# A change to a kernel

A Trainium2 kernel in Tile for eight cores. Each change is traced through the code before it is run; then its result is given, and at the end why.

## The inputs

From the reference program:

~~~python
D_MODEL = 1024
BATCH = 1
SEQ = 256
DEPTH = 1
HEAD_DIM = 64
MOBA_HEADS = 8
SB_HEADS = 8
MOBA_WIDTH = MOBA_HEADS * HEAD_DIM
SB_WIDTH = SB_HEADS * HEAD_DIM
MOBA_BLOCK = 256
MOBA_TOPK = 3
MOBA_Q_CHUNK = 16
SB_Q_BLOCK = 128
MEM_TOKENS = 256
X_HEADS = 4
X_HEAD_DIM = 128
X_WIDTH = X_HEADS * X_HEAD_DIM
D_FF = 4 * D_MODEL
IN_COLS = 3 * MOBA_WIDTH + 3 * SB_WIDTH + 2 * D_MODEL
RMS_EPS = 1e-6
NEG = -1e30
kernel_name = "hybrid_moba_stickbreak_gated_block"
_drawn_inputs = setup_float32
def setup_float32(seed: int = 0) -> dict:
    key = jax.random.key(0)
    ks = jax.random.split(key, 20)
    def w(k, shape, fan_in):
        return jax.random.normal(k, shape, jnp.float32) * (fan_in ** -0.5)
    def gain(k, shape):
        return 1.0 + 0.02 * jax.random.normal(k, shape, jnp.float32)
    L = DEPTH
    return {
        "x": jax.random.normal(ks[0], (BATCH, SEQ, D_MODEL), jnp.float32),
        "mem": jax.random.normal(ks[1], (BATCH, MEM_TOKENS, D_MODEL), jnp.float32),
        "g_mix": gain(ks[2], (L, D_MODEL)),
        "w_in": w(ks[3], (L, D_MODEL, IN_COLS), D_MODEL),
        "w_br_moba": w(ks[4], (L, MOBA_WIDTH, D_MODEL), MOBA_WIDTH),
        "w_br_sb": w(ks[5], (L, SB_WIDTH, D_MODEL), SB_WIDTH),
        "w_out": w(ks[6], (L, D_MODEL, D_MODEL), D_MODEL),
        "g_cross": gain(ks[7], (L, D_MODEL)),
        "g_mem": gain(ks[8], (L, D_MODEL)),
        "w_xq": w(ks[9], (L, D_MODEL, X_WIDTH), D_MODEL),
        "w_xkv": w(ks[10], (L, D_MODEL, 2 * X_WIDTH), D_MODEL),
        "w_xo": w(ks[11], (L, X_WIDTH, D_MODEL), X_WIDTH),
        "g_mlp": gain(ks[12], (L, D_MODEL)),
        "w_up": w(ks[13], (L, D_MODEL, D_FF), D_MODEL),
        "w_down": w(ks[14], (L, D_FF, D_MODEL), D_FF),
        "g_final": gain(ks[15], (D_MODEL,)),
    }
def setup_float32(seed=0):
    import zlib
    import numpy as np
    out = dict(_drawn_inputs(seed))
    spreads = {}
    factors = {'g_mix': 5.273, 'g_cross': 8.0, 'g_mem': 8.0, 'g_mlp': 9.989, 'g_final': 8.056}
    for name, (base, spread) in spreads.items():
        noise = np.random.default_rng([zlib.crc32(name.encode()), seed]).standard_normal(out[name].shape)
        drawn = base * np.exp(spread * noise) if base else spread * noise
        out[name] = __import__('jax').numpy.asarray(drawn.astype(out[name].dtype))
    for name, factor in factors.items():
        out[name] = (out[name] * factor).astype(out[name].dtype)
    return out
def setup_inputs():
    return {k: jnp.asarray(v).astype(jnp.bfloat16) for k, v in setup_float32(0).items()}
~~~

## The kernel

This version passes the check below.

~~~python
from concourse import mybir, bass
from concourse import masks
from concourse.libnrt import PhysicalAddress, get_dma_mask_from_physical, logical_to_physical_core_id
BF = mybir.dt.bfloat16
F16 = mybir.dt.float16
F32 = mybir.dt.float32
ACT = mybir.ActivationFunctionType
OP = mybir.AluOpType
AX = mybir.AxisListType
ALL8 = ("core_a", "core_b", "hbm")
GROUPS = [list(range(8))]
EPS = 1e-6
def input_shard_spec():
    return {
        "w_br_moba": (None, None, ALL8),
        "w_br_sb": (None, None, ALL8),
        "w_out": (None, ALL8, None),
        "w_xkv": (None, None, ALL8),
        "w_up": (None, None, ALL8),
        "w_down": (None, ALL8, None),
    }
def kernel(tc, ins, outs):
    nc = tc.nc
    out = outs[0]
    x_d, mem_d, w_in = ins["x"][0], ins["mem"][0], ins["w_in"][0]
    w_qkv = w_in[:, 0:3072].rearrange("(p k) (t j h c) -> p k t j h c", k=8, t=2, j=3, h=8)
    w_gate = w_in[:, 3072:5120].rearrange("(p k) (t s c) -> p k t s c", k=8, t=2, s=8)
    with tc.manual_schedule(), tc.sbuf_pool(name="sb", bufs=1) as sb, tc.psum_pool(name="ps", bufs=7) as psp, tc.psum_pool(name="pw", bufs=1) as pwp:
        def T(name, shape, dt):
            return sb.tile(shape, dt, name=name)
        def PS(name, shape, dt=F32):
            return psp.tile(shape, dt, name=name, tag="ps")
        e0 = T("e0", [128, 8, 256], F16)
        e1 = [T("e1a", [128, 8, 128], F16), T("e1b", [128, 8, 128], F16)]
        e2 = [T("e2a", [128, 8, 128], F16), T("e2b", [128, 8, 128], F16)]
        e4 = [T("e4a", [128, 8, 64], BF), T("e4b", [128, 8, 64], BF), T("e4c", [128, 8, 128], BF)]
        pieces = [(0, (0, 1, 2, 3)), (1, (0, 1, 2, 3)), (0, (4, 5, 6, 7)), (1, (4, 5, 6)), (1, (7,))]
        e5 = [T("e5" + "abcde"[n], [128, 8, 16 * len(cbs)], BF) for n, (h, cbs) in enumerate(pieces)]
        e6 = e0[:].bitcast(BF)
        shared = [t[:] for t in [e0] + e1 + e2 + e4 + e5]
        with tc.collective(replica_groups=GROUPS, shared_outs=shared, sems=15) as cc:
            sem = cc.sems
            def gather(i, dst, src):
                n = cc.remote_dma_broadcast_einops(dst[:], src, remote_sem=sem[i], repeat="R p f -> S p R f")
                cc.wait_inc(sem[i], n, acquire=[dst[:]])
            def alltoall(i, dst, src):
                n = cc.remote_dma_broadcast_einops(dst[:], src, remote_sem=sem[i], rearrange="R p S f -> S p R f")
                cc.wait_inc(sem[i], n, acquire=[dst[:]])
            def after(dma, inst):
                tc.add_manual_dep(dma.ins, inst.ins.name, mybir.DependencyInfo(mybir.DependencyClass.Sync, mybir.DependencyReason.DATA))
            x_t = T("x_t", [128, 2, 1024], BF)
            xv = x_d.rearrange("(t p) d -> p t d", p=128)
            pid_s = nc.sync.partition_id()
            nc.scalar.dma_start(out=x_t[:, 0], in_=xv[:, 0])
            nc.scalar.dma_start(out=x_t[:, 1], in_=xv[:, 1])
            gmix = T("gmix", [128, 8], BF)
            nc.scalar.dma_start(out=gmix[:], in_=ins["g_mix"][0].rearrange("(p k) -> p k", k=8))
            nc.scalar.preload_act_table_set("natural_log_exp_and_others")
            wqk = [None, None]
            for t in (1, 0):
                wqk[t] = T("wqk%d" % t, [128, 8, 2, 64], BF)
                for j in range(2):
                    nc.sync.dma_start(out=wqk[t][:, :, j], in_=w_qkv[:, :, t, j, bass.ds(pid_s, 1), :].rearrange("p k a c -> p k (a c)"))
            wv = T("wv", [128, 8, 2, 64], BF)
            for t in (1, 0):
                nc.sync.dma_start(out=wv[:, :, t], in_=w_qkv[:, :, t, 2, bass.ds(pid_s, 1), :].rearrange("p k a c -> p k (a c)"))
            wg = T("wg", [128, 8, 2, 128], BF)
            for t in range(2):
                nc.sync.dma_start(out=wg[:, :, t], in_=w_gate[:, :, t, bass.ds(pid_s, 1), :].rearrange("p k a c -> p k (a c)"))
            mem_t = T("mem_t", [128, 2, 1024], BF)
            nc.sync.dma_start(out=mem_t[:, 0], in_=mem_d[0:128, :])
            nc.sync.dma_start(out=mem_t[:, 1], in_=mem_d[128:256, :])
            wbr = T("wbr", [128, 8, 128], BF)
            nc.sync.dma_start(out=wbr[0:64], in_=ins["w_br_moba"][0].rearrange("(s d) c -> d s c", d=64))
            nc.sync.dma_start(out=wbr[64:128], in_=ins["w_br_sb"][0].rearrange("(s d) c -> d s c", d=64))
            gmem = T("gmem", [128, 8], BF)
            nc.sync.dma_start(out=gmem[:], in_=ins["g_mem"][0].rearrange("(p k) -> p k", k=8))
            glr = T("glr", [24, 128], BF)
            nc.sync.dma_start(out=glr[0:8], in_=ins["g_cross"][0].rearrange("(k p) -> k p", p=128))
            nc.sync.dma_start(out=glr[8:16], in_=ins["g_mlp"][0].rearrange("(k p) -> k p", p=128))
            nc.sync.dma_start(out=glr[16:24], in_=ins["g_final"][0:1024].rearrange("(k p) -> k p", p=128))
            wo = T("wo", [128, 1024], BF)
            nc.sync.dma_start(out=wo[:, 0:256], in_=ins["w_out"][0][:, 0:256])
            nones = T("nones", [128, 128], BF)
            nc.vector.memset(nones[:], -1.0)
            wz = T("wz", [128, 512], BF)
            nc.vector.memset(wz[:], 0.0)
            idb = T("idb", [128, 128], BF)
            masks.make_identity(nc, idb[:])
            id2 = T("id2", [128, 2, 256], BF)
            nc.vector.memset(id2[:], 0.0)
            ones_m = T("ones_m", [128, 128], BF)
            nc.vector.memset(ones_m[:], 1.0 / 1024)
            ones_h = T("ones_h", [128, 128], F16)
            nc.vector.memset(ones_h[:], 1.0)
            one = T("one", [1, 1], F32)
            nc.vector.memset(one[:], 1.0)
            epst = T("epst", [128, 1], F32)
            nc.vector.memset(epst[:], EPS)
            ngm = T("ngm", [128, 128], BF)
            nc.vector.memset(ngm[:], 0.0)
            slopes = T("slopes", [128, 8], F32)
            for h in range(8):
                nc.vector.memset(slopes[:, h:h + 1], 2.0 ** (-(h + 1)))
            nsuf = T("nsuf", [128, 128], BF)
            nc.gpsimd.affine_select(out=nsuf[:], in_=nones[:], pattern=[[-1, 128]], compare_op=OP.is_ge, fill=0.0, base=0, channel_multiplier=1)
            nc.gpsimd.affine_select(out=ngm[:], in_=ngm[:], pattern=[[1, 128]], compare_op=OP.is_gt, fill=-1e30, base=0, channel_multiplier=-1)
            ali = T("ali", [128, 384], F32)
            nc.gpsimd.iota(ali[:, 0:128], pattern=[[1, 128]], base=0, channel_multiplier=-1, allow_small_or_imprecise_dtypes=True)
            nc.gpsimd.iota(ali[:, 128:384], pattern=[[1, 256]], base=-128, channel_multiplier=-1, allow_small_or_imprecise_dtypes=True)
            nc.gpsimd.affine_select(out=ali[:, 0:128], in_=ali[:, 0:128], pattern=[[-1, 128]], compare_op=OP.is_ge, fill=-1e32, base=0, channel_multiplier=1)
            nc.gpsimd.affine_select(out=ali[:, 128:384], in_=ali[:, 128:384], pattern=[[-1, 256]], compare_op=OP.is_ge, fill=-1e32, base=128, channel_multiplier=1)
            pid_p = nc.gpsimd.partition_id()
            gmem_f = T("gmem_f", [128, 8], F32)
            slope = T("slope", [128, 1], F32)
            nc.gpsimd.tensor_copy(slope[:], slopes[:, bass.ds(pid_p, 1)])
            ali_b = T("ali_b", [128, 384], BF)
            nc.gpsimd.tensor_scalar(ali_b[:], ali[:], slope[:], None, op0=OP.mult)
            sel = T("sel", [128, 2, 32], BF)
            nc.gpsimd.tensor_copy(id2[:, 0, 0:128], idb[:])
            nc.gpsimd.tensor_copy(id2[:, 1, 128:256], idb[:])
            nc.gpsimd.tensor_copy(sel[:], id2[:, :, bass.ds(pid_p * 32, 32)])
            warm = pwp.tile([128, 512], F32, name="warm", tag="pw")
            def keep_warm(n):
                for _ in range(n):
                    nc.tensor.matmul(warm[:], nones[:], wz[:], start=True, stop=True)
            keep_warm(5)
            idf = T("idf", [128, 128], F32)
            nc.vector.tensor_copy(idf[:], idb[:])
            idh = T("idh", [128, 128], F16)
            nc.vector.tensor_copy(idh[:], idb[:])
            gmix_f = T("gmix_f", [128, 8], F32)
            junk = T("junk", [128, 1024], F32)
            xss = T("xss", [128, 2], F32)
            rstd = T("rstd", [128, 2], F32)
            junk2 = T("junk2", [128, 1024], BF)
            nc.vector.scalar_tensor_tensor(junk2[:], x_t[:, 0], 1.0 / 1024, x_t[:, 0], OP.mult, OP.mult, accum_out=xss[:, 0:1])
            nc.vector.tensor_copy(gmix_f[:], gmix[:])
            nc.scalar.activation(junk[:], x_t[:, 1], ACT.Square, scale=1.0 / 32, accum_out=xss[:, 1:2])
            xg = T("xg", [128, 8, 256], F16)
            pts = [PS("pt", [128, 2, 256], BF) for _ in range(4)]
            for t in range(2):
                for k in range(8):
                    nc.tensor.transpose(pts[k // 2][:, k % 2, t * 128:t * 128 + 128], x_t[:, t, k::8], idb[:])
            def evac_x(k):
                if k >= 6:
                    nc.scalar.activation(xg[:, k], pts[k // 2][:, k % 2], ACT.Copy, scale=gmix_f[:, k:k + 1])
                else:
                    nc.vector.tensor_scalar(xg[:, k], pts[k // 2][:, k % 2], gmix_f[:, k:k + 1], None, op0=OP.mult)
            nc.scalar.activation(rstd[:], xss[:], ACT.Ln, bias=epst[:])
            nc.scalar.activation(rstd[:], rstd[:], ACT.Exp, scale=-0.5)
            for k in (0, 1, 2, 3, 6, 7):
                evac_x(k)
            for k in (4, 5):
                evac_x(k)
            keep_warm(1)
            zps = PS("zps", [128, 384])
            nc.tensor.matmul(zps[:, 0:128], idb[:], ngm[:], start=True, stop=True)
            nc.tensor.matmul(zps[:, 256:384], idb[:], ngm[:], start=False, stop=True, skip_group_check=True)
            rps = PS("rps", [128, 256])
            qkp = {}
            def qk_mm(t, ks, first):
                for k in ks:
                    nc.tensor.matmul(qkp[t][:], wqk[t][:, k].rearrange("p j c -> p (j c)"), xg[:, k], start=(first and k == ks[0]), stop=(k == 5))
            qkp[1] = PS("qkp", [128, 256])
            qk_mm(1, (0, 1, 2), True)
            for t in range(2):
                nc.tensor.matmul(rps[:, t * 128:t * 128 + 128], rstd[:, t:t + 1].to_broadcast([128, 128]), idf[:], start=True, stop=True)
            qk_mm(1, (3, 6, 7, 4, 5), False)
            rbc = T("rbc", [128, 256], F32)
            nc.scalar.copy(rbc[:], rps[:])
            qTs = [T("qTa", [128, 256], F32), T("qTb", [128, 256], F16)]
            kTs = [T("kTa", [128, 256], F32), T("kTb", [128, 256], F16)]
            for t in (1, 0):
                if t == 0:
                    qkp[t] = PS("qkp", [128, 256])
                    qk_mm(0, (0, 1, 2, 3, 6, 7, 4, 5), True)
                r0 = 64 * t
                nc.vector.scalar_tensor_tensor(qTs[t][r0:r0 + 64], qkp[t][0:64], 0.125, rbc[0:64], OP.mult, OP.mult)
                nc.vector.tensor_tensor(kTs[t][r0:r0 + 64], qkp[t][64:128], rbc[64:128], op=OP.mult)
            sps = [PS("sps", [128, 128]), PS("sps", [128, 256])]
            nc.tensor.matmul(sps[1][:], idb[:], ali_b[:, 128:384], start=True, stop=True)
            nc.tensor.matmul(sps[0][:], idb[:], ali_b[:, 0:128], start=True, stop=True)
            nc.tensor.matmul(zps[:, 0:256], kTs[1][64:128, 0:128], qTs[1][64:128, :], start=False, stop=True, skip_group_check=True)
            nc.tensor.matmul(zps[:, 256:384], kTs[1][64:128, 128:256], qTs[1][64:128, 128:256], start=False, stop=True, skip_group_check=True)
            vps = [PS("vps", [128, 128]) for _ in range(2)]
            def v_mm(t):
                for k in range(8):
                    nc.tensor.matmul(vps[t][:], xg[:, k, t * 128:t * 128 + 128], wv[:, k].rearrange("p t c -> p (t c)"), start=(k == 0), stop=(k == 7))
            v_mm(0)
            nc.tensor.matmul(sps[1][:], qTs[0][0:64, 128:256], kTs[0][0:64, :], start=False, stop=True, skip_group_check=True)
            nc.tensor.matmul(sps[0][:], qTs[0][0:64, 0:128], kTs[0][0:64, 0:128], start=False, stop=True, skip_group_check=True)
            az = T("az", [128, 384], F32)
            l_t = T("l_t", [128, 384], F16)
            r_hi = T("r_hi", [128, 384], BF)
            r_lo = T("r_lo", [128, 384], BF)
            nmx = T("nmx", [128, 2], F32)
            prc = T("prc", [128, 2], F32)
            psum_ = T("psum_", [128, 2], F32)
            p_t = T("p_t", [128, 384], F16)
            a_t = T("a_t", [128, 384], F16)
            v_t = T("v_t", [128, 2, 128], F16)
            tsl = (slice(0, 128), slice(128, 384))
            def suffix(lh, lo, rh):
                nc.tensor.matmul(zps[:, 0:384], lh[:], rh[:], start=False, stop=True, skip_group_check=True)
                nc.tensor.matmul(zps[:, 128:256], lo[:], rh[:, 256:384], start=False, stop=True, skip_group_check=True)
            def gate_mm(t, ks):
                for k in ks:
                    nc.tensor.matmul(gps[t][:], wg[:, k, t], xg[:, k], start=(k == 0), stop=(k == 7))
            r_f = T("r_f", [128, 384], F32)
            nc.scalar.activation(az[:], zps[:], ACT.Abs)
            nc.vector.tensor_scalar(r_f[:], zps[:], 0.0, None, op0=OP.max)
            nc.scalar.activation(az[:], az[:], ACT.Exp, scale=-1.0)
            nc.scalar.activation(l_t[:], az[:], ACT.Ln, bias=1.0)
            nc.vector.tensor_copy(r_hi[:], r_f[:])
            for t in (1, 0):
                nc.vector.tensor_reduce(nmx[:, t:t + 1], sps[t][:], axis=AX.X, op=OP.max, negate=True)
            nc.vector.tensor_tensor(r_lo[:], r_f[:], r_hi[:], op=OP.subtract)
            gps = [PS("gps", [128, 256]), PS("gps", [128, 256])]
            v_mm(1)
            suffix(nsuf, nones, r_hi)
            suffix(nsuf, nones, l_t)
            suffix(nsuf, nones, r_lo)
            nc.scalar.activation(v_t[:, 0], vps[0][:], ACT.Copy, scale=rstd[:, 0:1])
            for t in (1, 0):
                nc.scalar.activation(p_t[:, tsl[t]], sps[t][:], ACT.Exp, bias=nmx[:, t:t + 1], accum_out=psum_[:, t:t + 1])
                nc.vector.reciprocal(prc[:, t:t + 1], psum_[:, t:t + 1])
                nc.vector.tensor_scalar(p_t[:, tsl[t]], p_t[:, tsl[t]], prc[:, t:t + 1], None, op0=OP.mult)
            nc.scalar.activation(v_t[:, 1], vps[1][:], ACT.Copy, scale=rstd[:, 1:2])
            nc.scalar.activation(a_t[:], zps[:], ACT.Exp)
            mss = T("mss", [128, 3], F32)
            nc.scalar.activation(junk[:], mem_t[:, 0], ACT.Square, accum_out=mss[:, 0:1])
            nc.scalar.preload_act_table_set("sigmoid_and_others")
            ptp = [PS("ptp", [128, 128], F16), PS("ptp", [128, 256], F16)]
            pT = T("pT", [128, 384], F16)
            for i in range(2):
                nc.tensor.transpose(ptp[1][:, 128 * i:128 * i + 128], p_t[:, 128 + 128 * i:256 + 128 * i], idh[:])
            nc.vector.tensor_copy(pT[:, 128:384], ptp[1][:])
            gate_mm(0, range(0, 4))
            nc.tensor.transpose(ptp[0][:], p_t[:, 0:128], idh[:])
            nc.vector.tensor_copy(pT[:, 0:128], ptp[0][:])
            gate_mm(0, range(4, 6))
            gt = T("gt", [128, 2, 256], F32)
            def gate_act(t):
                nc.vector.tensor_tensor(gt[:, t], gps[t][:], rbc[:], op=OP.mult)
                nc.scalar.activation(gt[:, t], gt[:, t], ACT.Sigmoid)
            ops = [PS("ops", [128, 128]) for _ in range(2)]
            o_t = [T("o_ta", [128, 128], F16), T("o_tb", [128, 128], F16)]
            for h in range(2):
                for r0, src in ((64, a_t), (0, pT)):
                    nc.tensor.matmul(ops[h][r0:r0 + 64, :], v_t[:, 0, r0:r0 + 64], src[:, 128 * h:128 * h + 128], start=True, stop=(h == 0), tile_position=(0, r0))
                    if h == 1:
                        nc.tensor.matmul(ops[h][r0:r0 + 64, :], v_t[:, 1, r0:r0 + 64], src[:, 256:384], start=False, stop=True, tile_position=(0, r0))
                i_o = nc.vector.tensor_copy(o_t[h][:], ops[h][:])
                gather(1 + h, e1[h], o_t[h][:])
            nc.gpsimd.tensor_copy(gmem_f[:], gmem[:])
            after(nc.sync.dma_start(out=wo[:, 256:1024], in_=ins["w_out"][0][:, 256:1024]), i_o)
            wxkv = T("wxkv", [128, 8, 128], BF)
            nc.sync.dma_start(out=wxkv[:], in_=ins["w_xkv"][0].rearrange("(p k) c -> p k c", k=8))
            wxq = T("wxq", [128, 8, 512], BF)
            wxq_d = ins["w_xq"][0].rearrange("(k p) c -> p k c", p=128)
            for ks in (slice(0, 2), slice(2, 4), slice(4, 6)):
                nc.sync.dma_start(out=wxq[:, ks], in_=wxq_d[:, ks])
            mrs = T("mrs", [128, 2], F32)
            mg = T("mg", [128, 8, 256], F16)
            mps = [None] * 4
            gate_mm(0, range(6, 8))
            def mem_sq(h):
                hs = slice(512 * h, 512 * h + 512)
                nc.vector.scalar_tensor_tensor(junk2[:, hs], mem_t[:, 1, hs], 1.0, mem_t[:, 1, hs], OP.mult, OP.mult, accum_out=mss[:, 1 + h:2 + h])
            gate_act(0)
            mem_sq(0)
            gate_mm(1, range(8))
            def mem_tr(i):
                if i == 0:
                    mps[i] = pwp.tile([128, 2, 256], BF, name="mps_w", tag="pw")
                else:
                    mps[i] = PS("mps", [128, 2, 256], BF)
                for k in range(2):
                    for u in range(2):
                        nc.tensor.transpose(mps[i][:, k, u * 128:u * 128 + 128], mem_t[:, u, 2 * i + k::8], idb[:])
            mem_tr(0)
            glp = PS("glp", [128, 24], BF)
            nc.tensor.transpose(glp[:], glr[:], idb[0:24, 0:24])
            gl = T("gl", [128, 24], BF)
            def evac_mem(k, eng):
                if eng is nc.vector:
                    nc.vector.tensor_scalar(mg[:, k], mps[k // 2][:, k % 2], gmem_f[:, k:k + 1], None, op0=OP.mult)
                else:
                    nc.scalar.activation(mg[:, k], mps[k // 2][:, k % 2], ACT.Copy, scale=gmem_f[:, k:k + 1])
            gate_act(1)
            nc.scalar.preload_act_table_set("natural_log_exp_and_others")
            nc.vector.tensor_copy(gl[:], glp[:])
            mem_sq(1)
            nc.vector.tensor_tensor(mss[:, 1:2], mss[:, 1:2], mss[:, 2:3], op=OP.add)
            nc.scalar.activation(mrs[:], mss[:, 0:2], ACT.Ln, scale=1.0 / 1024, bias=epst[:])
            nc.scalar.activation(mrs[:], mrs[:], ACT.Exp, scale=-0.5)
            mrs_h = T("mrs_h", [128, 2], F16)
            mrs_l = T("mrs_l", [128, 2], F16)
            m0 = T("m0", [128, 256], F16)
            m1 = T("m1", [128, 256], F16)
            m_t = T("m_t", [128, 256], F16)
            for h in range(2):
                yps = [PS("yps", [128, 128]) for t in range(2)]
                for s in range(8):
                    for t in range(2):
                        nc.tensor.matmul(yps[t][:], wbr[64 * t:64 * t + 64, s], e1[h][64 * t:64 * t + 64, s], start=(s == 0), stop=(s == 7), tile_position=(64 * t, 0))
                ts = slice(128 * h, 128 * h + 128)
                nc.vector.tensor_tensor(m0[:, ts], yps[0][:], gt[:, 0, ts], op=OP.mult)
                nc.vector.tensor_tensor(m1[:, ts], yps[1][:], gt[:, 1, ts], op=OP.mult)
                nc.vector.tensor_tensor(m_t[:, ts], m0[:, ts], m1[:, ts], op=OP.add)
            mem_tr(1)
            nc.vector.tensor_copy(mrs_h[:], mrs[:])
            nc.vector.tensor_tensor(mrs_l[:], mrs[:], mrs_h[:], op=OP.subtract)
            evac_mem(0, nc.vector)
            xp = [T("xpa", [128, 8, 4, 32], F16), T("xpb", [128, 8, 4, 32], F16)]
            wps = {}
            for h in range(2):
                for j in range(2):
                    wps[h, j] = PS("wp_", [128, 4, 128])
                    for c in range(4):
                        cb = 4 * j + c
                        nc.tensor.matmul(wps[h, j][:, c], wo[:, 128 * cb:128 * cb + 128], m_t[:, 128 * h:128 * h + 128], start=True, stop=True)
            def evac_w(copy, h, j):
                return copy(xp[j][:, 4 * h:4 * h + 4].rearrange("p s c t -> p c s t"), wps[h, j][:].rearrange("p c (s t) -> p c s t", s=4))
            for h in range(2):
                evac_w(nc.scalar.copy, h, 0)
                i_xp = evac_w(nc.vector.tensor_copy, h, 1)
            for j in range(2):
                alltoall(3 + j, e2[j], xp[j][:].rearrange("p s c t -> p s (c t)"))
            mem_tr(2)
            mem_tr(3)
            for k in (3, 2, 4, 5):
                evac_mem(k, nc.scalar)
            for k in (1, 6, 7):
                evac_mem(k, nc.vector)
            kvps = PS("kvps", [128, 256])
            def kv_mm(ks):
                for k in ks:
                    nc.tensor.matmul(kvps[:], wxkv[:, k], mg[:, k], start=(k == 0), stop=(k == 5))
            mrp = PS("mrp", [128, 256])
            for u in range(2):
                for v, m in enumerate((mrs_h, mrs_l)):
                    nc.tensor.matmul(mrp[:, u * 128:u * 128 + 128], m[:, u:u + 1].to_broadcast([128, 128]), idh[:], start=(v == 0), stop=(v == 1))
            mrbc = T("mrbc", [128, 256], F32)
            nc.scalar.copy(mrbc[:], mrp[:])
            after(nc.sync.dma_start(out=wxq[:, 6:8], in_=wxq_d[:, 6:8]), i_xp)
            xt = [PS("xta", [128, 4, 32]), PS("xtb", [128, 4, 32])]
            x1g = T("x1g", [128, 8, 32], F16)
            sq = T("sq", [128, 8, 32], BF)
            for h in range(2):
                for c in range(4):
                    cb = 4 * h + c
                    for u in range(2):
                        nc.tensor.matmul(xt[h][:, c], x_t[:, u, 128 * cb:128 * cb + 128], sel[:, u], start=(c == 0 and u == 0), stop=True, skip_group_check=True)
            kv_mm((0, 3, 1, 2, 4, 6, 7, 5))
            kv_t = T("kv_t", [128, 256], F16)
            def x1_half(h):
                for r in range(8):
                    nc.tensor.matmul(xt[h][:].rearrange("p c t -> p (c t)"), idh[:], e2[h][:, r], start=False, stop=True, skip_group_check=True)
                hs = slice(4 * h, 4 * h + 4)
                if h == 1:
                    nc.scalar.activation(sq[:, hs], xt[h][:], ACT.Square)
                nc.vector.tensor_tensor(x1g[:, hs], xt[h][:], gl[:, hs].unsqueeze(2).to_broadcast([128, 4, 32]), op=OP.mult)
                if h == 0:
                    nc.scalar.activation(sq[:, hs], xt[h][:], ACT.Square)
            i_kv = nc.vector.tensor_tensor(kv_t[:], kvps[:], mrbc[:], op=OP.mult)
            gather(0, e0, kv_t[:])
            x1_half(0)
            x1_half(1)
            wxo = T("wxo", [128, 4, 1024], BF)
            wxo_d = ins["w_xo"][0].rearrange("(k p) c -> p k c", p=128)
            for i in range(4):
                d = nc.sync.dma_start(out=wxo[:, :, 256 * i:256 * i + 256], in_=wxo_d[:, :, 256 * i:256 * i + 256])
                if i == 0:
                    after(d, i_kv)
            wup = T("wup", [128, 8, 512], BF)
            wup_d = ins["w_up"][0].rearrange("(k p) c -> p k c", p=128)
            for ks in (slice(0, 2), slice(4, 5)):
                nc.sync.dma_start(out=wup[:, ks], in_=wup_d[:, ks])
            q2p = PS("q2p", [128, 4, 32])
            def q2_mm(ks):
                for k in ks:
                    for h in range(4):
                        nc.tensor.matmul(q2p[:, h], wxq[:, k, 128 * h:128 * h + 128], x1g[:, k], start=(k == 0 and h == 0), stop=(k == 7), skip_group_check=True)
            ssp = PS("ssp", [128, 32])
            def ss_mm(ks):
                for k in ks:
                    nc.tensor.matmul(ssp[:], ones_m[:], sq[:, k], start=(k == 0), stop=(k == 7))
            q2_mm(range(0, 4))
            ss_mm(range(8))
            q2_mm(range(4, 8))
            r1 = T("r1", [128, 32], F32)
            q2T = T("q2T", [128, 4, 32], F16)
            nc.scalar.activation(r1[:], ssp[:], ACT.Ln, bias=epst[:])
            nc.scalar.activation(r1[:], r1[:], ACT.Exp, scale=-0.5)
            nc.vector.scalar_tensor_tensor(q2T[:], q2p[:], 128 ** -0.5, r1[:].unsqueeze(1).to_broadcast([128, 4, 32]), OP.mult, OP.mult)
            s2p = PS("s2p", [128, 256])
            for h in range(4):
                nc.tensor.matmul(s2p[32 * h:32 * h + 32, :], q2T[:, h], e0[:, h], start=True, stop=True, tile_position=(0, 32 * h))
            vx = T("vx", [128, 4, 2, 128], F16)
            vtp = [PS("vtp", [128, 2, 2, 128], F16) for _ in range(2)]
            for h in range(4):
                for m in range(2):
                    nc.tensor.transpose(vtp[h // 2][:, h % 2, m], e0[:, 4 + h, 128 * m:128 * m + 128], idh[:])
            nm2 = T("nm2", [128, 1], F32)
            nc.vector.tensor_reduce(nm2[:], s2p[:], axis=AX.X, op=OP.max, negate=True)
            nc.vector.tensor_copy(vx[:, 0:2], vtp[0][:])
            p2 = T("p2", [128, 256], F16)
            l2 = T("l2", [128, 1], F32)
            nc.scalar.activation(p2[:], s2p[:], ACT.Exp, bias=nm2[:], accum_out=l2[:])
            nc.scalar.copy(vx[:, 2:4], vtp[1][:])
            nc.vector.reciprocal(l2[:], l2[:])
            p2tp = PS("p2tp", [128, 2, 128], F16)
            for m in range(2):
                nc.tensor.transpose(p2tp[:, m], p2[:, 128 * m:128 * m + 128], idh[:])
            dl = T("dl", [128, 128], F16)
            nc.vector.tensor_scalar(dl[:], idh[:], l2[:], None, op0=OP.mult)
            lbp = PS("lbp", [128, 128])
            nc.tensor.matmul(lbp[:], ones_h[:], dl[:], start=True, stop=True)
            p2T = T("p2T", [128, 2, 128], F16)
            nc.vector.tensor_copy(p2T[:], p2tp[:])
            o2p = PS("o2p", [128, 4, 32])
            for h in range(4):
                for m in range(2):
                    nc.tensor.matmul(o2p[:, h], vx[:, h, m], p2T[:, m, 32 * h:32 * h + 32], start=(m == 0), stop=(m == 1))
            lb = T("lb", [128, 4, 32], F32)
            nc.scalar.copy(lb[:], lbp[:].rearrange("p (h t) -> p h t", h=4))
            o2T = T("o2T", [128, 4, 32], F16)
            nc.vector.tensor_tensor(o2T[:], o2p[:], lb[:], op=OP.mult)
            warm = pwp.tile([128, 512], F32, name="warm2", tag="pw")
            keep_warm(2)
            hblocks = [(0, 1), (4, 5), (2, 3, 6, 7)]
            h3 = [T("h3" + "abc"[n], [128, len(cbs), 32], BF) for n, cbs in enumerate(hblocks)]
            sq2 = T("sq2", [128, 8, 2, 2, 16], BF)
            i_h3 = []
            def x2_blocks(n, o, c0):
                j = c0 // 4
                for cb in (c0, c0 + 1):
                    for h in range(4):
                        nc.tensor.matmul(xt[j][:, cb % 4], wxo[:, h, 128 * cb:128 * cb + 128], o2T[:, h], start=False, stop=True, skip_group_check=True)
                i_h3.append(nc.vector.tensor_tensor(h3[n][:, o:o + 2], xt[j][:, c0 % 4:c0 % 4 + 2], gl[:, 8 + c0:10 + c0].unsqueeze(2).to_broadcast([128, 2, 32]), op=OP.mult))
            for n, cbs in enumerate(hblocks):
                for o in range(0, len(cbs), 2):
                    x2_blocks(n, o, cbs[o])
                gather((5, 6, 12)[n], e4[n], h3[n][:].rearrange("p c t -> p (c t)"))
            for j in range(2):
                nc.scalar.activation(sq2[:, 4 * j:4 * j + 4].rearrange("p c h i t -> p (c h) i t"), xt[j][:].rearrange("p c (h t) -> p (c h) t", h=2).unsqueeze(2).to_broadcast([128, 8, 2, 16]), ACT.Square)
            for k in (5, 2, 3, 6, 7):
                d = nc.sync.dma_start(out=wup[:, k], in_=wup_d[:, k])
                if k in (5, 6):
                    after(d, i_h3[0 if k == 5 else 3])
            wdn = T("wdn", [128, 4, 1024], BF)
            wdn_d = ins["w_down"][0].rearrange("(k p) c -> p k c", p=128)
            for i in range(4):
                fs, cs = slice(2 * (i % 2), 2 * (i % 2) + 2), slice(512 * (i // 2), 512 * (i // 2) + 512)
                nc.sync.dma_start(out=wdn[:, fs, cs], in_=wdn_d[:, fs, cs])
            keep_warm(1)
            ups = [PS("ups", [128, 256]) for _ in range(4)]
            u2 = T("u2", [128, 4, 256], BF)
            u_r = T("u_r", [128, 4, 256], BF)
            def up_mm(n):
                cbs = hblocks[n]
                e4v = e4[n][:].rearrange("p r (c t) -> p c r t", c=len(cbs))
                order = [(i, f) for i in range(min(2, len(cbs))) for f in range(4)] + [(i, f) for f in range(4) for i in range(2, len(cbs))]
                for i, f in order:
                        k = cbs[i]
                        nc.tensor.matmul(ups[f][:], wup[:, k, 128 * f:128 * f + 128], e4v[:, i], start=(k == 0), stop=(k == 7))
            up_mm(0)
            ss2p = PS("ss2p", [128, 32])
            for k in range(8):
                nc.tensor.matmul(ss2p[:].rearrange("p (h t) -> p h t", h=2), ones_m[:], sq2[:, k, :, 0], start=(k == 0), stop=(k == 7))
            d2 = T("d2", [128, 32], F32)
            nc.vector.tensor_scalar(d2[:], ss2p[:], EPS, None, op0=OP.add)
            x2d = T("x2d", [128, 8, 32], F32)
            x2d_h = T("x2d_h", [128, 8, 32], BF)
            x2d_l = T("x2d_l", [128, 8, 32], BF)
            for j in range(2):
                nc.vector.tensor_tensor(x2d[:, 4 * j:4 * j + 4], xt[j][:], d2[:].unsqueeze(1).to_broadcast([128, 4, 32]), op=OP.mult)
            ez = T("ez", [128, 32], F32)
            nc.vector.scalar_tensor_tensor(ez[:], d2[:], EPS, d2[:], OP.mult, OP.mult)
            ezr = T("ezr", [1, 2, 8, 16], F32)
            nc.vector.tensor_copy(ezr[:], ez[0:1].rearrange("p (h t) -> p h t", h=2).unsqueeze(2).to_broadcast([1, 2, 8, 16]))
            nc.gpsimd.tensor_copy(x2d_h[:], x2d[:])
            nc.gpsimd.tensor_tensor(x2d_l[:], x2d[:], x2d_h[:], op=OP.subtract)
            def rows_ms(dst, sq_, cbs):
                for cb in cbs:
                    for g in range(4):
                        nc.tensor.matmul(dst[32 * g:32 * g + 32], sq_(cb).rearrange("p i t -> p (i t)"), ones_m[:, 0:1], start=False, stop=(cb == 7), tile_position=(0, 32 * g), skip_group_check=True)
            up_mm(1)
            up_mm(2)
            for f in range(4):
                nc.scalar.activation(u_r[:, f], ups[f][:], ACT.Relu)
                nc.vector.tensor_tensor(u2[:, f], u_r[:, f], u_r[:, f], op=OP.mult)
            u2v = u2[:].rearrange("p f (s h t) -> p f h s t", s=8, h=2)
            p5 = [T("p5" + "abcde"[n], [128, 8, len(cbs), 16], BF) for n, (h, cbs) in enumerate(pieces)]
            for n, (h, cbs) in enumerate(pieces):
                tiles = [cbs[i:i + 2] for i in range(0, len(cbs), 2)]
                dps = [PS("dps", [128, len(bs), 128]) for bs in tiles]
                for fs in (((0,), (1,), (2,), (3,)) if n == 0 else ((0, 1), (2, 3)) if n < 3 else ((0, 1, 2, 3),)):
                    for dp, bs in zip(dps, tiles):
                        for i, cb in enumerate(bs):
                            for f in fs:
                                nc.tensor.matmul(dp[:, i].rearrange("p (s t) -> p s t", s=8), wdn[:, f, 128 * cb:128 * cb + 128], u2v[:, f, h], start=(f == 0 and i == 0), stop=(f == 3), skip_group_check=True)
                for m, (dp, bs) in enumerate(zip(dps, tiles)):
                    dst = p5[n][:, :, 2 * m:2 * m + len(bs)].rearrange("p s b t -> p b s t")
                    (nc.vector.tensor_copy if m else nc.scalar.copy)(dst, dp[:].rearrange("p b (s t) -> p b s t", s=8))
                alltoall((7, 8, 9, 13, 14)[n], e5[n], p5[n][:].rearrange("p s b t -> p s (b t)"))
            zp = [[PS("zp", [128, 4, 16]) for q in range(2)] for h in range(2)]
            def preload(h):
                for q in range(2):
                    for v, part in enumerate((x2d_h, x2d_l)):
                        nc.tensor.matmul(zp[h][q][:], idb[:], part[:, 4 * q:4 * q + 4, 16 * h:16 * h + 16], start=(v == 0), stop=True, skip_group_check=True)
            sq3 = [T("sq3" + "ab"[h], [128, 8, 2, 16], BF) for h in range(2)]
            zg = [T("zg" + "ab"[h], [128, 8, 2, 16], BF) for h in range(2)]
            fin = [T("fin" + "ab"[h], [128, 256], BF) for h in range(2)]
            r3 = [T("r3" + "ab"[h], [128, 1], F32) for h in range(2)]
            r3p, zr = {}, {}
            def zsum(n):
                h, cbs = pieces[n]
                q, o = cbs[0] // 4, cbs[0] % 4
                for r in range(8):
                    nc.tensor.matmul(zp[h][q][:, o:o + len(cbs)].rearrange("p c t -> p (c t)"), idb[:], e5[n][:, r], start=False, stop=True, skip_group_check=True)
            def square_gain(h, q):
                qs = slice(4 * q, 4 * q + 4)
                zv = zp[h][q][:].unsqueeze(2).to_broadcast([128, 4, 2, 16])
                nc.scalar.activation(sq3[h][:, qs], zv, ACT.Square)
                nc.vector.tensor_tensor(zg[h][:, qs], zv, gl[:, 16 + 4 * q:20 + 4 * q].unsqueeze(2).unsqueeze(3).to_broadcast([128, 4, 2, 16]), op=OP.mult)
            def sums(h, q):
                if q == 0:
                    r3p[h] = PS("r3p", [128, 1])
                    nc.tensor.matmul(r3p[h][:], ezr[:, h].rearrange("p c t -> p (c t)"), one[:], start=True, stop=True, skip_group_check=True)
                rows_ms(r3p[h], lambda cb: sq3[h][:, cb], range(4 * q, 4 * q + 4))
            def to_rows(h):
                zr[h] = [PS("zr", [128, 128]) for _ in range(2)]
                for cb in range(8):
                    g, j = cb // 2, cb % 2
                    nc.tensor.matmul(zr[h][j][32 * g:32 * g + 32], zg[h][:, cb].rearrange("p i t -> p (i t)"), idb[:], start=True, stop=True, tile_position=(0, 32 * g), skip_group_check=True)
            def norm(h):
                nc.scalar.activation(r3[h][:], r3p[h][:], ACT.Ln)
                nc.scalar.activation(r3[h][:], r3[h][:], ACT.Exp, scale=-0.5)
            def finish(h):
                nc.vector.tensor_scalar(fin[h][:, 0:128], zr[h][0][:], r3[h][:], None, op0=OP.mult)
                nc.scalar.activation(fin[h][:, 128:256], zr[h][1][:], ACT.Copy, scale=r3[h][:])
            preload(0)
            zsum(0)
            square_gain(0, 0)
            preload(1)
            zsum(2)
            square_gain(0, 1)
            zsum(1)
            square_gain(1, 0)
            sums(0, 0)
            zsum(3)
            sums(0, 1)
            norm(0)
            zsum(4)
            square_gain(1, 1)
            to_rows(0)
            finish(0)
            sums(1, 0)
            sums(1, 1)
            norm(1)
            to_rows(1)
            finish(1)
            for arm in tc.SwitchCoreId([mybir.EngineType.Pool]):
                rank = arm.logical % 8
                masks_ = []
                for r in range(8):
                    src = logical_to_physical_core_id(arm.logical - rank + r, arm.node_id_4)
                    dst = logical_to_physical_core_id(arm.logical - rank, arm.node_id_4)
                    masks_.append(get_dma_mask_from_physical(src, dst))
                to = PhysicalAddress.from_phys(dst, node_id=arm.node_id_4)
                n_in = sum(bin(m).count("1") for m in masks_)
                for h in range(2):
                    for g in range(4):
                        cc.remote_dma(e6[32 * g + 16 * h:32 * g + 16 * h + 16, rank], fin[h][32 * g:32 * g + 16], remote_sem=sem[10 + h], pid=to.pnc, routing_id=to.rid, dma_engine_mask=masks_[rank])
                if rank == 0:
                    for h in range(2):
                        cc.wait_inc(sem[10 + h], 4 * n_in, acquire=[e0[32 * g + 16 * h:32 * g + 16 * h + 16] for g in range(4)])
            ov = out[0].rearrange("(r h t) (g j) -> h g t r j", h=2, t=16, g=4)
            for h in range(2):
                for g in range(4):
                    (nc.scalar if g % 2 else nc.sync).dma_start(out=ov[h, g], in_=e6[32 * g + 16 * h:32 * g + 16 * h + 16])
~~~

## The check

Each version is built for the chip and then run in the instruction-level simulator with its race detector on. The run must end, and the outputs must be finite and agree with the reference within bounds. A version can fail by a data race, a semaphore race, a deadlock, NaN or inf, wrong values, a read of memory that it has not written, or a refusal by the build. The simulator fills memory that was never written with NaN and refuses most reads of bytes that still belong to an earlier tile. Tile gives a tile its slot at its first write; tiles of one tag take their slots in the order in which the code first writes them, while other ready work may be reordered; a deadlock over slots is found when the kernel is built.

## Change 1, to the kernel above

~~~diff
--- before.py
+++ after.py
@@ -119,7 +119,7 @@
             sel = T("sel", [128, 2, 32], BF)
             nc.gpsimd.tensor_copy(id2[:, 0, 0:128], idb[:])
             nc.gpsimd.tensor_copy(id2[:, 1, 128:256], idb[:])
-            nc.gpsimd.tensor_copy(sel[:], id2[:, :, bass.ds(pid_p * 32, 32)])
+            nc.gpsimd.tensor_copy(sel[:], id2[:].rearrange("p u (k e) -> p u k e", e=8)[:, :, :, bass.ds(pid_p, 1)].rearrange("p u k e -> p u (k e)"))
             warm = pwp.tile([128, 512], F32, name="warm", tag="pw")
             def keep_warm(n):
                 for _ in range(n):
@@ -322,7 +322,7 @@
                         cb = 4 * j + c
                         nc.tensor.matmul(wps[h, j][:, c], wo[:, 128 * cb:128 * cb + 128], m_t[:, 128 * h:128 * h + 128], start=True, stop=True)
             def evac_w(copy, h, j):
-                return copy(xp[j][:, 4 * h:4 * h + 4].rearrange("p s c t -> p c s t"), wps[h, j][:].rearrange("p c (s t) -> p c s t", s=4))
+                return copy(xp[j][:, :, :, 16 * h:16 * h + 16].rearrange("p s c t -> p c s t"), wps[h, j][:].rearrange("p c (t s) -> p c s t", s=8))
             for h in range(2):
                 evac_w(nc.scalar.copy, h, 0)
                 i_xp = evac_w(nc.vector.tensor_copy, h, 1)
@@ -574,11 +574,10 @@
                 n_in = sum(bin(m).count("1") for m in masks_)
                 for h in range(2):
                     for g in range(4):
-                        cc.remote_dma(e6[32 * g + 16 * h:32 * g + 16 * h + 16, rank], fin[h][32 * g:32 * g + 16], remote_sem=sem[10 + h], pid=to.pnc, routing_id=to.rid, dma_engine_mask=masks_[rank])
+                        cc.remote_dma(e6[64 * h + 16 * g:64 * h + 16 * g + 16, rank], fin[h][32 * g:32 * g + 16], remote_sem=sem[10 + h], pid=to.pnc, routing_id=to.rid, dma_engine_mask=masks_[rank])
                 if rank == 0:
                     for h in range(2):
-                        cc.wait_inc(sem[10 + h], 4 * n_in, acquire=[e0[32 * g + 16 * h:32 * g + 16 * h + 16] for g in range(4)])
-            ov = out[0].rearrange("(r h t) (g j) -> h g t r j", h=2, t=16, g=4)
+                        cc.wait_inc(sem[10 + h], 4 * n_in, acquire=[e0[64 * h:64 * h + 64]])
+            ov = out[0].rearrange("(h k) (g j) -> h g k j", h=2, g=4)
             for h in range(2):
-                for g in range(4):
-                    (nc.scalar if g % 2 else nc.sync).dma_start(out=ov[h, g], in_=e6[32 * g + 16 * h:32 * g + 16 * h + 16])
+                nc.sync.dma_start(out=ov[h], in_=e6[64 * h:64 * h + 64].rearrange("(g t) r j -> g (t r) j", g=4))
~~~

### Trace

1. The diff, hunk by hunk.
 - Hunk 1: `sel` [128,2,32] BF takes a strided column pick of `id2` [128,2,256] on GpSimd instead of a contiguous run at `pid_p * 32`.
 - Hunk 2: `evac_w` changes which columns of `wps[h, j]` (tag "ps") go to which slots of `xp[j]` [128,8,4,32]. ScalarE does j=0, VectorE does j=1.
 - Hunk 3: the `remote_dma` destination rows in `e6` move from 32g+16h to 64h+16g. The acquire for `sem[10 + h]` becomes `e0[64 * h:64 * h + 64]`. `ov` gets a new view. Eight output DMAs become two, on the sync queue, with a source view that merges dims.
 - Pool tags, tile sizes and semaphore counts are unchanged.

2. Hunk 1, values. `id2[p, u, c]` is 1 where c = 128u + p, from the copies `id2[:, 0, 0:128]` and `id2[:, 1, 128:256]`. Splitting 256 into (k e) with e=8 gives column 8k+e. Fixing e = pid leaves `sel[p,u,k]` = 1 where 128u + p = 8k + rank. For rank 3: k=0 picks token 3, k=16 picks token 131 (u=1, p=3), k=31 picks token 251. The largest column is 8*31+7 = 255, so the index stays in bounds. `id2` is written on the same engine just before, and Tile tracks that read-after-write.

3. Hunk 1, shape. After `bass.ds(pid_p, 1)` the dims are k (step 8, count 32) and e (step 1, count 1). `"p u k e -> p u (k e)"` merges a unit dim on the inside. Does the builder accept it? As addressing, a unit dim never moves, so step 8, count 32 describes it exactly. Whether the rearrange drops the unit dim before testing strides is not printed. The old `"p k a c -> p k (a c)"` cases had matching strides, so they do not settle it. A small doubt remains about the build. The operand itself is legal: partition in dim 0, free steps of 256 and 8 elements.

4. Hunk 2, by hand. `wps[h, j][:, c, n]` holds the token 128h + n. With `"p c (t s) -> p c s t", s=8`, n = 8t + s, where t is 0..15. The destination is `xp[j][:, s, c, 16h + t]`.
 - h=0, s=0, t=0: token 0 goes to rank 0, slot 0.
 - h=0, s=5, t=7: token 61 goes to rank 5, slot 7, and 8*7+5 = 61.
 - h=1, s=7, t=15: token 255 goes to rank 7, slot 31, and 8*31+7 = 255.
 This is the map k to 8k+rank that `sel` uses, so residual and projection meet on the same token in `xt`.

5. Hunk 2, coverage and legality. Each half writes all eight s with 16 slots, so two halves fill 8*4*32 of each `xp[j]` before `alltoall(3 + j, ...)`. The destination has free dims c, s, t with steps 32, 128, 1; the source has 128, 1, 8. That is the same number of dims as before. The PSUM read has step 8 fp32, which costs speed only. One engine writes each `xp[j]`, so there is no new cross-engine pair.

6. Does anything downstream depend on contiguous tokens? Cross attention uses memory keys with no mask. `up_mm` lays columns out as (r, t), `u2v` splits them as s, h, t, and `x2d_h[:, ..., 16 * h:16 * h + 16]` uses the same local index. The causal parts (`ngm`, `ali`, `nsuf`) come before the exchange. The permutation survives to `fin` intact.

7. Hunk 3, the remote writes. `fin[h][32g + t]` holds the local token 16h+t and features 256g to 256g+255. It lands in `e6[64h + 16g + t, rank]`. h=0 covers rows 0-63 (g=0: 0-15, g=3: 48-63) and h=1 covers rows 64-127. No two (h,g) overlap, and ranks use distinct middle indices. Each sender still makes four transfers per half, so `4 * n_in` holds, and `e0[64h:64h+64]` covers exactly the rows of that half. The wait loses nothing.

8. Hunk 3, the DRAM side. The global token is 8(16h+t)+r = 128h + 8t + r. `"(h k) (g j) -> h g k j"` gives row 128h + k with k = 8t + r, so `ov[h]` is [4, 128, 256]. The intended order (t r) matches k: t=2, r=3 is k=19, row 128h+19. As mathematics the output is right.

9. Hunk 3, the SBUF source: `e6[64 * h:64 * h + 64].rearrange("(g t) r j -> g (t r) j", g=4)`. The row of `e6` is 8*256 = 2048 elements. Flat steps are g: 16 rows, t: 2048, r: 256, j: 1. Because 8*256 = 2048, t and r merge arithmetically into step 256, count 128. The pattern becomes dim 0 with 4 entries stepping 16 partitions, then 128 x 256 elements = 64 KiB after each. But t is a partition index: t=1 is the next partition, not the next 4096 bytes of the same one. The merge places partition movement in a later dim.

10. Can an SBUF operand of a DMA do that? The Trainium skill's DMA page, in its rules for kernel authors, says the partition comes from dim 0 only; later steps run on inside that partition, and a pattern past the row end reaches whatever is allocated after it. Here dim 0 names only partitions 64h, 64h+16, 64h+32 and 64h+48. For h=0, g=0, entries 0-7 stay inside the 4096-byte row of partition 0; entry 8 (t=1, r=0) falls at byte 4096, past the end of `e6`, where partition 1 was meant. The page's exemption is for a destination walked through a shape register; this is a plain source.

11. How would that show? If addressing follows the chip, 120 of 128 rows per g come from bytes past the row in other tiles, giving wrong values or an out-of-bounds read. If the builder checks that an SBUF view keeps its partitions in dim 0, it refuses the line. If builder and simulator treat the pattern as flat, the output is correct. The deciding builder lines are not printed. The removed code took 16 consecutive partitions in dim 0 for each of its eight DMAs, so it never met this question.

12. Weighing. The token permutation in hunks 1 and 2, the remote rows and the semaphore counts all agree. The fault is the output source view, which folds partitions into a free dim, an operand that the hardware rule does not allow. A refusal at build would be met first, and the unit-dim merge of `sel` adds a little to that side. Wrong values or a read beyond the tile come next. A pass remains possible if the view is taken flat throughout. The forecast is that the build refuses the kernel.

Verdict before the run: the build refuses it (chance of passing: 38 in 100).

### Result

The version read memory that it had not written, or went out of bounds.

~~~text
concourse.bass_interp.WorkerFailure: Worker process crashed during simulation: 2 (exit code 1), 3 (exit code 1), 4 (exit code 1), 5 (exit code 1), 6 (exit code 1), 8 (exit code 1)
Worker 2 raised ValueError: e0_105: access pattern [[32768, 4], [256, 128], [1, 256]] at element offset 0, with 2-byte elements, spans bytes [0, 65536) of each partition, counted from the tensor's first byte there, but the tensor's bytes there are [0, 4096). On trn2 a run past the end does not wrap into the next partition: it lands on whatever is allocated after the tensor in the same one. Keep the access inside the tensor, or allocate one tensor that covers the whole range
(The other workers' errors are in this exception's `raised`, and on stderr.)
~~~

## Why change 1 failed

Another version passed the same check. Against the failing version:

~~~diff
--- before.py
+++ after.py
@@ -36,8 +36,8 @@
         e4 = [T("e4a", [128, 8, 64], BF), T("e4b", [128, 8, 64], BF), T("e4c", [128, 8, 128], BF)]
         pieces = [(0, (0, 1, 2, 3)), (1, (0, 1, 2, 3)), (0, (4, 5, 6, 7)), (1, (4, 5, 6)), (1, (7,))]
         e5 = [T("e5" + "abcde"[n], [128, 8, 16 * len(cbs)], BF) for n, (h, cbs) in enumerate(pieces)]
-        e6 = e0[:].bitcast(BF)
-        shared = [t[:] for t in [e0] + e1 + e2 + e4 + e5]
+        e6 = T("e6", [32, 8, 1024], BF)
+        shared = [t[:] for t in [e0] + e1 + e2 + e4 + e5 + [e6]]
         with tc.collective(replica_groups=GROUPS, shared_outs=shared, sems=15) as cc:
             sem = cc.sems
             def gather(i, dst, src):
@@ -120,6 +120,7 @@
             nc.gpsimd.tensor_copy(id2[:, 0, 0:128], idb[:])
             nc.gpsimd.tensor_copy(id2[:, 1, 128:256], idb[:])
             nc.gpsimd.tensor_copy(sel[:], id2[:].rearrange("p u (k e) -> p u k e", e=8)[:, :, :, bass.ds(pid_p, 1)].rearrange("p u k e -> p u (k e)"))
+            nc.gpsimd.memset(e6[:].rearrange("p r j -> p (r j)").bitcast(F32), 0.0)
             warm = pwp.tile([128, 512], F32, name="warm", tag="pw")
             def keep_warm(n):
                 for _ in range(n):
@@ -574,10 +575,10 @@
                 n_in = sum(bin(m).count("1") for m in masks_)
                 for h in range(2):
                     for g in range(4):
-                        cc.remote_dma(e6[64 * h + 16 * g:64 * h + 16 * g + 16, rank], fin[h][32 * g:32 * g + 16], remote_sem=sem[10 + h], pid=to.pnc, routing_id=to.rid, dma_engine_mask=masks_[rank])
+                        cc.remote_dma(e6[16 * h:16 * h + 16, rank, 256 * g:256 * g + 256], fin[h][32 * g:32 * g + 16], remote_sem=sem[10 + h], pid=to.pnc, routing_id=to.rid, dma_engine_mask=masks_[rank])
                 if rank == 0:
                     for h in range(2):
-                        cc.wait_inc(sem[10 + h], 4 * n_in, acquire=[e0[64 * h:64 * h + 64]])
-            ov = out[0].rearrange("(h k) (g j) -> h g k j", h=2, g=4)
+                        cc.wait_inc(sem[10 + h], 4 * n_in, acquire=[e6[16 * h:16 * h + 16]])
+            ov = out[0].rearrange("(h t r) j -> h t r j", h=2, r=8)
             for h in range(2):
-                nc.sync.dma_start(out=ov[h], in_=e6[64 * h:64 * h + 64].rearrange("(g t) r j -> g (t r) j", g=4))
+                nc.sync.dma_start(out=ov[h], in_=e6[16 * h:16 * h + 16])
~~~

The message names the tensor `e0` and an access pattern, and that pattern is the source view of the new output DMA, `e6[64 * h:64 * h + 64].rearrange("(g t) r j -> g (t r) j", g=4)`. `e6` was `e0[:].bitcast(BF)`, so its row is 8*256 = 2048 elements, or 4096 bytes. The split makes g step 16 rows, 16*2048 = 32768. It merges t (step 2048) with r (step 256) into step 256, count 128. That gives `[[32768, 4], [256, 128], [1, 256]]`; offset 0 fits h=0.

Dim 0 alone names the partition, so the remaining dims reach element 127*256 + 255. That is 32768 elements, bytes [0, 65536), against the [0, 4096) the tensor owns. Entries 0 to 7 fit; the other 120 run past.

The rule is in the Trainium skill's DMA page and in the message, which agree. The page gives it as measured on trn2: such a DMA builds, runs and reads unrelated bytes. A chip would be harmed too, with wrong output (this kernel: not run).

The repair cures it. `e6` becomes its own `[32, 8, 1024]` tile. Each (rank, g) part lands at `e6[16 * h:16 * h + 16, rank, 256 * g:256 * g + 256]`, so t is the partition and r, j lie along the row. The DMA reads `e6[16 * h:16 * h + 16]` unmerged, matching `"(h t r) j -> h t r j"`.

The trace in hindsight. Steps 9 and 10 reached the cause with the right numbers: step 256, count 128, 64 KiB against 4096 bytes. Step 11 rightly counted 120 of 128 entries outside. Step 12 went wrong: "a refusal at build would be met first". It took an operand the hardware does not honour to be one the builder rejects.

The very rule cited in step 10 says that this form "Builds and runs but mis-addresses", and that neuron-cc rejects only the plain transposed form. With 65536 bytes against 4096, a read past the tensor's end followed from the printed code and that page; that the simulator stops at it, rather than returning wrong values, is shown only by the message. Step 11 had listed that outcome, but also left open a flat reading with correct output, which kept the chance of passing at 38. The cited rule gave no support to that reading for a plain source.

Step 3's doubt about the unit-dim merge in `sel` also fed the build forecast. The passing version keeps that line and passes the check, so the builder accepts it. The remaining steps on token order, remote rows and counts stand.

To carry over. When a change merges dims of an SBUF view for a DMA, write the pattern as [step, count] and compare the extent of all dims after the first with one row of the tensor. If it exceeds the row, and the partition step has merged into a smaller one, as t's did here into step 256, expect an out-of-bounds access rather than a build refusal.
